# A change to a kernel

A Trainium2 kernel in raw Bass. Each change is traced through the code before it is run; then its result is given, and at the end why.

## The inputs

From the reference program:

~~~python
D_MODEL = 1024
BATCH = 1
SEQ = 256
DEPTH = 2
DEC_BATCH = 1
DEC_SEQ = 32
PAST_LEN = 512
CHUNK = 64
HEAD_DIM = 64
A_HEADS = 4
IDX_HEADS = 8
IDX_DIM = 32
TOPK_MAX = 256
B_GROUPS = 4
B_CHUNK = 128
C_HEADS = 4
D_HEADS = 4
BRANCH_WIDTH = 4 * HEAD_DIM
N_BRANCH = 4
D_FF = 2816
CONV_W = 3
Q_BLOCK = 128
ROPE_THETA = 10000.0
EPS = 1e-6
F_BIAS_INIT = 2.0
IN_SIZES = (A_HEADS * HEAD_DIM, A_HEADS * HEAD_DIM, A_HEADS * HEAD_DIM,
            IDX_HEADS * IDX_DIM, IDX_DIM, IDX_HEADS,
            B_GROUPS * HEAD_DIM, B_GROUPS * HEAD_DIM,
            C_HEADS * HEAD_DIM, C_HEADS * HEAD_DIM, C_HEADS * HEAD_DIM, C_HEADS,
            D_HEADS * HEAD_DIM, D_HEADS * HEAD_DIM, D_HEADS * HEAD_DIM)
IN_COLS = sum(IN_SIZES)
kernel_name = 'hybrid_streaming_encoder_step'
~~~

The reference program's inputs, by name, type and shape:

~~~text
x_prompt: float32 [1, 256, 1024]
x_sample: float32 [1, 32, 1024]
cache_a_k: float32 [2, 1, 512, 4, 64]
cache_a_v: float32 [2, 1, 512, 4, 64]
cache_a_kidx: float32 [2, 1, 512, 32]
cache_c_k: float32 [2, 1, 512, 4, 64]
cache_c_v: float32 [2, 1, 512, 4, 64]
cache_c_logf: float32 [2, 1, 512, 4]
cache_d_k: float32 [2, 1, 512, 4, 64]
cache_d_v: float32 [2, 1, 512, 4, 64]
state_ffn_conv: float32 [2, 1, 2, 5632]
c_prompt: float32 [1, 1024]
c_sample: float32 [1, 1024]
norm1_g: float32 [2, 1024]
norm2_g: float32 [2, 1024]
w_mod: float32 [2, 1024, 6144]
b_mod: float32 [2, 6144]
w_in: float32 [2, 1024, 3116]
f_bias: float32 [2, 4]
lnv_g: float32 [2, 256]
lnv_b: float32 [2, 256]
w_spatial: float32 [2, 4, 128, 128]
b_spatial: float32 [2, 4, 128]
w_branch: float32 [2, 4, 256, 1024]
w_gate: float32 [2, 1024, 4096]
b_gate: float32 [2, 4096]
w_out: float32 [2, 1024, 1024]
w_up: float32 [2, 1024, 5632]
w_conv: float32 [2, 3, 5632]
b_conv: float32 [2, 5632]
w_down: float32 [2, 2816, 1024]
final_g: float32 [1024]
~~~

## The kernel

This version passes the check below. Parts that the changes do not touch are left out, as marked.

~~~python
from contextlib import ExitStack
import concourse.bass as bass
from concourse import mybir
F32 = mybir.dt.float32
F32R = mybir.dt.float32r
ALU = mybir.AluOpType
ACT = mybir.ActivationFunctionType
X = mybir.AxisListType.X
P = 128
DM = 1024
DEPTH = 2
TP, TS = 256, 32
T = TP + TS
# ... lines 14 to 16 left out
IH = 8
IDX = 32
FF = 2816
KT = DM // P
FT = FF // P
# ... lines 22 to 27 left out
AQI, AKI, MISC, BU, BV, DQ, DK, DV, AQ, AK, AV, CQ, CK, CV = 0, 2, 3, 4, 6, 8, 10, 12, 14, 16, 18, 20, 22, 24
# ... lines 29 to 39 stand in the diff
MOD_A_PAIRS, MOD_PAIRS = MOD_A // 2, NMOD // 2
MOD_B_PAIRS = MOD_PAIRS - MOD_A_PAIRS
# ... lines 42 to 60 stand in the diff
    return KT * tile[1] + tile[2] - LATE if tile[0] == "branch" else -1
CHUNK0, TURN0 = [0], [0]
# ... lines 63 to 68 left out
LAST_GROUPS = {0: 2, 2: 5, 5: 8}
# ... lines 70 to 86 stand in the diff
        if a < e:
            parts.append((tile, a - CHUNK0[n], e - CHUNK0[n], a - KT * q))
    return parts
# ... lines 90 to 94 left out
def mod_step(n):
# ... lines 96 to 101 stand in the diff
C_ID, C_ONE = 0, P
C_EPS = 2 * P
C_QS = C_EPS + 8
EARLY_CONST = C_QS + 32
C_PA, C_PI, C_ADM, C_CAUSAL, C_STRICT, C_STRICT1, C_SPAT, C_NTRI, C_NONE, C_REP = (EARLY_CONST + P * i for i in range(10))
# ... lines 107 to 112 left out
NCONST = C_HALF + 2
# ... lines 114 to 116 left out
V_CB = V_CONV + 3 * 2 * FT
V_ST = V_CB + 2 * FT
V_FB = V_ST + 4 * FT
V_BS = V_FB + 1
NVEC = V_BS + 2 * P
M_MOD, M_G1, M_G2, NMV = 0, NMOD, NMOD + KT, NMOD + 2 * KT
N_PROJ_STORES = 10
CC = T + 2
GAP = 2 + TP
UPB, SILB, PRODB = 0, 4, 6
def encoder(nc, x_fm, mod_first, mod_vecs, c_fm, stream, vecs, consts, final_g, keys_t, vals, kidx_t, logf_past, w_sp_t,
            y_fm, o_proj, o_ki, o_vb, o_logf, o_conv):
    with ExitStack() as ctx:
        top = [0]
        def place(name, shape, dt, at=None):
# ... lines 132 to 142 left out
        raw, _, _ = place("raw", [P, RING, PIECE], F32)
        whi, _, _ = place("whi", [P, RING, PIECE], F32R)
        wlo, _, _ = place("wlo", [P, RING, PIECE], F32R)
        cst, _, _ = place("cst", [P, NCONST], F32)
        vec, _, _ = place("vec", [P, NVEC], F32)
# ... lines 148 to 153 left out
        proj, proj_at, proj_n = place("proj", [P, NIN, T], F32)
# ... lines 155 to 169 left out
        at = [gates_at]
# ... lines 171 to 178 left out
        scr = scratch("scr", [P, 2, T])
# ... lines 180 to 184 left out
        fl8 = scratch("fl8", [P, 2, T])
# ... lines 186 to 191 left out
        lf, _, _ = place("lf", [8, T], F32)
        small, _, _ = place("small", [P, 64], F32)
# ... lines 194 to 207 left out
        shifts, _, _ = place("shifts", [P, NI, 2], F32)
        ctx.enter_context(nc.sbuf_tensor("fence", [P, top[0] - base + 64], mybir.dt.uint8))
        ps = ctx.enter_context(nc.psum_tensor("ps", [P, 8, 512], F32))
# ... lines 211 to 214 left out
        def signal(name, n):
            per_layer[name] = n
            return sem(name)
        raw_loaded = [sem(f"raw_loaded{s}") for s in range(RING)]
        bank_free = [sem(f"bank_free{b}") for b in range(2)]
# ... lines 220 to 230 left out
        first_loaded = [sem(f"first_loaded{i}") for i in range(MOD_A_PAIRS)]
# ... lines 232 to 240 stand in the diff
        squared = signal("squared", 2 * KT)
# ... lines 242 to 247 left out
        hl_ready = signal("hl_ready", 2 * KT)
        uh_ready = signal("uh_ready", 2 * KT)
        ul_ready = signal("ul_ready", 2 * KT)
        in_scaled = signal("in_scaled", NI)
        up_scaled = signal("up_scaled", NU)
        up_shifted = signal("up_shifted", NU)
# ... lines 254 to 259 stand in the diff
        centred = signal("centred", 1)
# ... lines 261 to 304 left out
        weighted = signal("weighted", 3 * KT)
# ... lines 306 to 312 stand in the diff
# ... lines 313 to 325 left out
        def upto(l, signal, k=None):
            n = per_layer[signal.name]
            return l * n + ((n if k is None else k) + start_at.get(signal.name, 0))
# ... lines 329 to 349 stand in the diff
            return SILB + j if j < 2 else UPB + j
# ... lines 351 to 355 left out
        def _(sp):
            rounds = stream.rearrange("l (r s) p n -> l r s p n", s=2)
# ... lines 358 to 363 left out
            sp.dma_start(cst[:, 0:EARLY_CONST], consts[:, 0:EARLY_CONST]).then_inc(start_loaded, 16)
# ... lines 365 to 386 stand in the diff
                if l == 0:
                    sp.dma_start(cst[:, EARLY_CONST:], consts[:, EARLY_CONST:]).then_inc(consts_loaded, 16)
                    sp.dma_start(fg[:], final_g).then_inc(consts_loaded, 16)
                sp.wait_ge(bank_free[0], taken(l, 0))
                sp.wait_ge(bank_free[1], taken(l, 0))
                sp.wait_ge(mod_ready, upto(l, mod_ready, 0))
# ... lines 393 to 410 stand in the diff
# ... lines 411 to 422 left out
                    if q == piece_at(41) + 5:
                        sp.wait_ge(pv_done, upto(l, pv_done, 4))
                        sp.dma_start(kvk[:], keys_t[l, 0]).then_inc(kv_a_loaded, 16)
# ... lines 426 to 431 stand in the diff
                        sp.dma_start(o_ki[l], proj[0:IDX, AKI, :]).then_inc(proj_stored, 16)
                        sp.dma_start(o_vb[l, 0], proj[:, BV, TP:T]).then_inc(proj_stored, 16)
                        sp.dma_start(o_vb[l, 1], proj[:, BV + 1, TP:T]).then_inc(proj_stored, 16)
                        sp.dma_start(o_logf[l], lf[0:NH, :]).then_inc(proj_stored, 16)
# ... lines 436 to 442 stand in the diff
# ... lines 443 to 448 left out
        def _(pool):
            for s in (*bank_free, lo_ready, piece_done, tail_stored):
                pool.sem_inc(s, 1)
            for l in range(DEPTH):
# ... lines 453 to 456 left out
                def lows(a, b):
                    n = (b - a) // RING
                    if n:
                        with pool.Fori(0, n) as r:
                            for j in range(RING):
                                low(slot_for(l, a + j), r * RING + (a + j))
                    for q in range(a + n * RING, b):
                        low(slot_for(l, q), q)
# ... lines 465 to 470 left out
                def lows_and_norm(q, n, steps):
                    for pieces, a, b in steps:
                        lows(q, q + pieces)
                        q += pieces
                        norm_low(n, a, b)
                        pool.sem_inc(settled, 1)
                    return q
                if l == 0:
                    pool.wait_ge(hl_ready, upto(l, hl_ready, KT))
# ... lines 480 to 488 stand in the diff
            ident = cst[:, C_ID:C_ID + P]
# ... lines 490 to 516 left out
            for l in range(DEPTH):
# ... lines 518 to 524 left out
                def product(out, slot, wcols, terms, ready=None, before=0):
                    n = len(terms)
                    for i, (k, high, low) in enumerate(terms):
                        if ready is not None:
                            pe.wait_ge(ready, upto(l, ready, before + i + 1))
                        a, b = k * P * wcols[0] + wcols[1] * P, k * P * wcols[0] + wcols[1] * P + P
                        mm(out, whi[:, slot, a:b], high, start=(i == 0 and wcols[2]), stop=False)
                        mm(out, whi[:, slot, a:b], low, start=False, stop=False)
                        last = mm(out, wlo[:, slot, a:b], high, start=False, stop=(i == n - 1 and wcols[3]))
                    return last
# ... lines 535 to 539 left out
                def first_tile(out, slot, n):
                    product(out, slot, (1, 0, True, False), u_terms[n][0:4], ul_ready, (n - 2) * KT)
                    sum_squares(l, n)
                    return product(out, slot, (1, 0, False, True), u_terms[n][4:KT], ul_ready, (n - 2) * KT + 4)
# ... lines 544 to 557 left out
                def swap(n):
# ... lines 559 to 565 stand in the diff
                        pe.wait_ge(v_tok, upto(l, v_tok, 1))
# ... lines 567 to 578 stand in the diff
                       proj[r:r + 32, AKI, 0:(c + 1) * P], start=True, stop=True).then_inc(dots, 1)
# ... lines 580 to 768 left out
                def branch_tile(q):
# ... lines 770 to 773 left out
                    if j < 0:
# ... lines 775 to 782 stand in the diff
                               [(oh[:, 2 * i + k, 0:T], ol[:, 2 * i + k, 0:T]) for k in range(2)])
                for q, tile in enumerate(TILES):
                    if tile[0] == "branch":
# ... lines 786 to 791 left out
                    if l == 0 and t == 0:
# ... lines 793 to 795 left out
                        for k, high, low in h_terms:
                            pe.wait_ge(hl_ready, upto(l, hl_ready, k + 1))
                            for b in range(2):
                                i = product(ps[:, b, 0:T], b, (1, 0, k == 0, k == KT - 1), [(k, high, low)])
# ... lines 800 to 809 stand in the diff
                            i = product(o, slot_for(l, q), (1, 0, True, True), u_terms[1])
                        i.then_inc(piece_done, 1)
# ... lines 812 to 828 stand in the diff
                    if t == 8:
                        pe.wait_ge(w_read, upto(l, w_read))
                        mm(ps[:, 7, 32:32 + IH], cst[0:TS, C_REP:C_REP + P], small[0:TS, 32:40], start=True, stop=True).then_inc(w_spread, 1)
# ... lines 832 to 890 left out
                    if t == mod_step(MOD_PAIRS - 1) + 1 and l + 1 < DEPTH:
# ... lines 892 to 900 stand in the diff
                    if convolved_tiles is not None:
# ... lines 902 to 921 stand in the diff
                    k0 = 0
                    t = DOWN_TILE + m
# ... lines 924 to 934 stand in the diff
            pe.wait_ge(squared, upto(DEPTH, squared, 0))
            mm(ps[:, 7, 0:T], cst[:, C_ONE:C_ONE + P], work[:, KT - 1, :], start=False, stop=True).then_inc(sums_ready, 1)
        @block.scalar
        def _(act):
# ... lines 939 to 950 left out
            for l in range(DEPTH):
                def in_order(ins, at=0):
                    count[0] += 1
                    ins.then_inc(act_own, 1)
                    act.wait_ge(act_own, count[0] + at)
                def high(q):
                    slot = slot_for(l, q)
                    act.wait_ge(raw_loaded[slot], loaded(l, q))
                    if l or q >= RING:
                        act.wait_ge(piece_done, upto(l, piece_done, done(q - RING)))
                    else:
                        act.wait_ge(piece_done, upto(l, piece_done, 0))
                    A(whi[:, slot, :], raw[:, slot, :], ACT.Copy).then_inc(hi_ready, 1)
                def high_in_loop(r, q, k, step):
                    slot = slot_for(l, q)
                    act.wait_ge(raw_loaded[slot], loaded(l, q, r * (16 * step // RING)))
                    act.wait_ge(piece_done, upto(l, piece_done, r * step + k))
# ... lines 968 to 974 stand in the diff
# ... lines 975 to 987 left out
                def norm_high(n, a, b):
                    h, src, w = (hh, work, T) if n == 1 else (oh, hup, CC)
# ... lines 990 to 1001 stand in the diff
                        high(q)
                    norm_high(1, 0, KT)
                else:
# ... lines 1005 to 1007 left out
                    for t in range(NI):
                        take_scaled(t)
# ... lines 1010 to 1017 stand in the diff
                    act.wait_ge(piece_done, upto(l, piece_done, q + 1))
# ... lines 1019 to 1111 left out
                for q, tile in enumerate(TILES):
# ... lines 1113 to 1115 left out
                    if tile[0] == "branch":
# ... lines 1117 to 1124 left out
                            relu(n)
# ... lines 1126 to 1133 stand in the diff
                        act.wait_ge(centred, upto(l, centred))
                        A(scr[:], proj[:, BV:BV + 2, :], ACT.Square).then_inc(centred_squared, 1)
                    if t == 13:
                        act.wait_ge(var_ready, upto(l, var_ready))
                        in_order(A(rstd[:], ps[:, 7, 0:T], ACT.Ln, scale=1.0 / 256, bias=eps))
                        A(rstd[:], rstd[:], ACT.Exp, scale=-0.5).then_inc(b_guess, 1)
# ... lines 1140 to 1146 stand in the diff
                        act.wait_ge(vb_turned, upto(l, vb_turned))
# ... lines 1148 to 1182 left out
                        sigmoid(*BULK[t])
# ... lines 1184 to 1200 stand in the diff
                nc.scalar.preload_act_table_set("silu_and_others")
                def shift_up(j):
                    act.wait_ge(up_scaled, upto(l, up_scaled, j + 1))
                    for g, (a, n) in enumerate(((2, TP), (4 + TP, TS))):
                        o = ps[:, up_bank(j), a:a + n]
                        i = A(o, o, ACT.Identity, bias=shifts[:, j, g:g + 1])
# ... lines 1207 to 1213 stand in the diff
                    if r is None and p == 0:
# ... lines 1215 to 1218 left out
                    if r is not None or p >= 1:
                        product_high(p - 1, 1 - odd)
# ... lines 1221 to 1227 stand in the diff
                    if g == 1 and (r is not None or p >= 2):
                        act.wait_ge(product_ready, upto(l, product_ready, p - 1))
                    act.wait_ge(state_in, upto(l, state_in, p * 2 + (g + 1)))
                    bank = up_bank(u) if r is None and p == 0 else UPB + u
                    A(conv[:, u, :], ps[:, bank, 2:2 + CC], ACT.Identity, scale=vec[:, at(V_CONV + 2 * 2 * FT + g * FT)],
                      bias=vec[:, at(V_CB + g * FT)])
# ... lines 1234 to 1258 left out
                def square_down(m):
                    square(m, DOWN_TILE + m)
                    if l + 1 < DEPTH:
                        u_high(1, m)
# ... lines 1263 to 1272 stand in the diff
            act.wait_ge(fin[2], 1)
            A(rstd[:], rstd[:], ACT.Exp, scale=-0.5).then_inc(fin[3], 1)
        @block.vector
        def _(dve):
# ... lines 1277 to 1341 left out
            for l in range(DEPTH):
                def in_order(ins, at=0):
                    count[0] += 1
                    ins.then_inc(dve_own, 1)
                    dve.wait_ge(dve_own, count[0] + at)
# ... lines 1347 to 1352 left out
                def normed(n, a, b):
                    half = [ps[:, bank, 2:2 + T] for bank in (6, 2 if n == 1 else 1)]
                    at = (n - 1) * KT
                    for k in range(a, b + 1):
# ... lines 1357 to 1360 left out
                        if k > a:
                            dve.wait_ge(x_scaled, upto(l, x_scaled, at + k))
# ... lines 1363 to 1369 stand in the diff
                    else:
                        V.tensor_scalar(shifts[:, j, :], gap, scale, None, ALU.mult)
# ... lines 1372 to 1378 stand in the diff
                                                   x[:, m, a:b], ALU.mult, ALU.add)
                    i.then_inc(bank_free[tile % 2], 1)
# ... lines 1381 to 1409 left out
                else:
# ... lines 1411 to 1417 stand in the diff
                def rotate(n):
# ... lines 1419 to 1424 stand in the diff
# ... lines 1425 to 1560 left out
                for tile in TILES:
                    if tile[0] == "branch":
# ... lines 1563 to 1571 left out
                    if t == 5:
                        dve.wait_ge(vecs_loaded, upto(l, vecs_loaded))
                        rotate(0)
# ... lines 1575 to 1585 stand in the diff
# ... lines 1586 to 1609 left out
                    if t == 14:
# ... lines 1611 to 1614 left out
                        for j in range(2):
# ... lines 1616 to 1623 stand in the diff
                        in_order(V.tensor_tensor_scan(fcum[:, 0:TP], ones8(TP), lf[:, 0:TP], 0.0, ALU.mult, ALU.add))
# ... lines 1625 to 1702 left out
                dve.wait_ge(merged_l, upto(l, merged_l))
# ... lines 1704 to 1710 stand in the diff
                    dve.wait_ge(bank_free[b], taken(l, DOWN_TILE // 2))
                V.memset(ps[:, 0:2, 0:2], 0.0).then_inc(pads_ready, 1)
# ... lines 1713 to 1719 stand in the diff
                def convolve(p, odd, g):
# ... lines 1721 to 1726 left out
                    up = ps[:, up_bank(u) if isinstance(p, int) and p == 0 else UPB + u, :]
# ... lines 1728 to 1734 stand in the diff
                    V.scalar_tensor_tensor(conv[:, u, :], up[:, 0:CC], w[0], conv[:, u, :], ALU.mult, ALU.add).then_inc(convolved, 1)
# ... lines 1736 to 1746 left out
                def pair(p, odd, first=False):
# ... lines 1748 to 1751 left out
# ... lines 1752 to 1758 stand in the diff
# ... lines 1759 to 1767 left out
                if l + 1 < DEPTH:
# ... lines 1769 to 1775 stand in the diff
# ... lines 1776 to 1794 left out
    for at, width in ((C_PA, HD), (C_PI, IDX)):
        half = width // 2
# ... lines 1797 to 1809 left out
        half = width // 2
# ... lines 1811 to 1838 left out
    stream = np.zeros((DEPTH, NPIECE, P, PIECE), np.float32)
# ... lines 1840 to 1843 left out
    at = np.concatenate([[0], np.cumsum(widths)])
# ... lines 1845 to 1865 left out
        stream[l] = np.concatenate([s[:NIN], mod[l, MOD_A:], mod[(l + 1) % DEPTH, :MOD_A], s[NIN:]])
# ... lines 1867 to 1902 left out
    lf = split(r["o_logf"].transpose(0, 2, 1))
# ... lines 1904 to 1908 left out
~~~

## The check

Each version is built for the chip and then run in the instruction-level simulator with its race detector on. The run must end, and the outputs must be finite and agree with the reference within bounds. A version can fail by a data race, a semaphore race, a deadlock, NaN or inf, wrong values, a read of memory that it has not written, or a refusal by the build. The simulator fills memory that was never written with NaN and refuses most reads of bytes that still belong to an earlier tile.

## Change 1, to the kernel above

~~~diff
--- before.py
+++ after.py
@@ -29,11 +29,12 @@
 NIN = 26
 ROPED = (AQI, AQI + 1, AKI, AQ, AQ + 1, AK, AK + 1)
 ROPED_EARLY = 3
-SWAP_AT = {4: (0, 1), 6: (2,), 22: (3,), 24: (4,), 26: (5,), 28: (6,)}
+SWAP_AT = {4: (0, 1), 5: (2,), 22: (3,), 24: (4,), 26: (5,), 28: (6,)}
 SWAP_BANK = (4, 3, 4, 4, 4, 4, 4)
 DOT_BANKS = (2, 3, 4, 6)
 MOD_BANK = 5
 FROW, WROW = 0, 32
+F_AT, W_AT = 64, 96
 PIECE = 1024
 NMOD = 48
 MOD_A = 16
@@ -42,19 +43,20 @@
 MOD_BLOCKS = NMOD // 4
 Q_IN, Q_GATE, Q_BRANCH, Q_OUT, Q_UP = 0, 26, 58, 66, 74
 Q_DOWN = Q_UP + 2 * FT
+S_OUT, S_UP, S_DOWN = Q_OUT - 1, Q_UP - 1, Q_DOWN - 1
 DOWN_SPLIT = (8, 7, 7)
 BR_BANKS = (2, 3, 4, 6, 7)
 IN_CHUNKS = ((0, 1), (1, 3), (3, 5), (5, 7), (7, 8), (8, 8))
 UP_CHUNKS = ((0, 2), (2, 5), (5, 8))
 BRANCHES = (1, 3, 2, 0)
 NB = len(BRANCHES)
-LATE = KT * (NB - 2) + 4
-TILES = [("in", t) for t in range(NIN)]
+LATE = KT * (NB - 2) + 5
+TILES = [("in", t) for t in range(NIN) if t != AKI]
 for _b in range(NB):
     for _m in range(KT):
         TILES.append(("gate", _b, _m))
         if _b == NB - 1 and _m >= 4:
-            TILES += [("branch", _g // KT, _g % KT) for _g in range(LATE + 3 * (_m - 4), LATE + 3 * (_m - 3))]
+            TILES += [("branch", _g // KT, _g % KT) for _g in range(LATE - 1 + 3 * (_m - 4), LATE - 1 + 3 * (_m - 3))]
         elif _b:
             TILES.append(("branch", _b - 1, _m))
 def late(tile):
@@ -70,17 +72,21 @@
 MERGED_AT = (2, 3, 6, 7, 4, 5, 0, 1)
 def slot_of(tile):
     return tile[1] if tile[0] == "in" else NIN + KT * tile[1] + tile[2]
-def stream_of(q):
-    return q if q < NIN else NMOD + q
+def in_no(t):
+    return TILES.index(("in", t))
 def gate_no(g):
     return TILES.index(("gate", g // KT, g % KT))
 def branch_no(g):
     return TILES.index(("branch", g // KT, g % KT))
 def piece_at(slot):
-    return slot if slot < NIN else CHUNK0[gate_no(slot - NIN)] // KT
+    return in_no(slot) if slot < NIN else CHUNK0[gate_no(slot - NIN)] // KT
 def parts_of(q):
-    if not NIN <= q < Q_OUT:
-        return [(("piece", q), 0, KT, 0)]
+    if q >= S_OUT:
+        return [(("piece", NMOD + q + 1), 0, KT, 0)]
+    if TILES[q] == ("in", MISC):
+        return [(("half", AKI), 0, 0, 0), (("half", MISC), 0, 0, 1)]
+    if TILES[q][0] == "in":
+        return [(("piece", TILES[q][1]), 0, KT, 0)]
     parts = []
     for n, tile in enumerate(TILES):
         a, e = max(CHUNK0[n], KT * q), min(CHUNK0[n + 1], KT * (q + 1))
@@ -96,6 +102,7 @@
     return 8 + 2 * n + (n >= MOD_B_PAIRS)
 NSPLIT = Q_DOWN + KT * 3
 NPIECE = NMOD + NSPLIT
+NSTEP = NSPLIT - 1
 RING = 4
 AHEAD = 3
 NI, NU = 6, 4
@@ -232,9 +239,9 @@
         c_loaded, x_loaded = sem("c_loaded"), sem("x_loaded")
         mod_loaded = signal("mod_loaded", 2 * 16 * MOD_PAIRS)
         mod_read = signal("mod_read", MOD_PAIRS)
-        hi_ready = signal("hi_ready", NSPLIT)
-        lo_ready = signal("lo_ready", NSPLIT)
-        piece_done = signal("piece_done", NSPLIT + 24)
+        hi_ready = signal("hi_ready", NSTEP)
+        lo_ready = signal("lo_ready", NSTEP)
+        piece_done = signal("piece_done", NSTEP + 24)
         rows_taken = signal("rows_taken", 2)
         rows_turned = signal("rows_turned", 2)
         mod_ready = signal("mod_ready", 2)
@@ -254,6 +261,9 @@
         swapped = signal("swapped", 7)
         roped = signal("roped", 7)
         w_turned = signal("w_turned", 1)
+        ki_turned = signal("ki_turned", 1)
+        ki_spread = signal("ki_spread", 1)
+        f_moved = signal("f_moved", 1)
         w_read = signal("w_read", 1)
         gelued = signal("gelued", 1)
         mean_ready = signal("mean_ready", 1)
@@ -306,7 +316,7 @@
         merged = signal("merged", KT)
         merged_h = signal("merged_h", KT)
         merged_l = signal("merged_l", KT)
-        late_added = signal("late_added", 4)
+        late_added = signal("late_added", 3)
         pads_ready = signal("pads_ready", 2)
         state_in = signal("state_in", 2 * FT)
         tap_ready = signal("tap_ready", 2 * FT)
@@ -329,21 +339,21 @@
         def taken(l, tiles):
             return l * TILES2 + (tiles + 1)
         def slot_for(l, piece):
-            return (l * NSPLIT + piece) % RING
+            return (l * NSTEP + piece) % RING
         def loaded(l, piece, more=0):
-            at = l * NSPLIT + piece
-            return more + 16 * sum(len(parts_of(n % NSPLIT)) for n in range(at % RING, at + 1, RING))
+            at = l * NSTEP + piece
+            return more + 16 * sum(len(parts_of(n % NSTEP)) for n in range(at % RING, at + 1, RING))
         def mod_pairs(l):
             return MOD_PAIRS if l + 1 < DEPTH else MOD_B_PAIRS
         act_own, dve_own = sem("act_own"), sem("dve_own")
         def done(q):
             if q < 0:
                 return q + 1
-            if q >= Q_OUT:
+            if q >= S_OUT:
                 return q + 1 + 24
             return last_tile(q) + 1
         def split_at(n):
-            return [q for q in range(AHEAD, Q_OUT + AHEAD) if max(done(q - RING), 0) == n]
+            return [q for q in range(AHEAD, S_OUT + AHEAD) if max(done(q - RING), 0) == n]
         def branch_bank(n):
             return TURN0[n] % 2 if late(TILES[n]) < 0 else BR_BANKS[late(TILES[n]) % len(BR_BANKS)]
         def up_bank(j):
@@ -365,22 +375,23 @@
             sp.dma_start(mvec[:], mod_vecs[:, 0:DEPTH * NMV]).then_inc(start_loaded, 16)
             load_first(8, MOD_A)
             for l in range(DEPTH):
-                def load(pair, slot):
-                    for j in range(2):
-                        sp.dma_start(raw[:, slot + j, :], rounds[l, pair, j]).then_inc(raw_loaded[slot + j], 16)
                 def load_piece(q):
                     slot = slot_for(l, q)
                     if l or q >= RING:
                         sp.wait_ge(lo_ready, upto(l, lo_ready, q - RING + 1))
                     for tile, a, e, c in parts_of(q):
                         o = raw[:, slot, c * P:(c + e - a) * P]
-                        if tile[0] == "branch":
+                        if tile[0] == "half":
+                            halves = lambda ap: ap.rearrange("p (k h n) -> p k h n", k=KT, h=2)
+                            sp.dma_start(halves(raw[:, slot, :])[:, :, c, :],
+                                         halves(stream[l, tile[1]])[:, :, 0, :]).then_inc(raw_loaded[slot], 16)
+                        elif tile[0] == "branch":
                             w = stream[l, NMOD + NIN + 4 * KT + 2 * BRANCHES[tile[1]] + tile[2] // 4]
                             n = tile[2] % 4 * P
                             sp.dma_start(o.rearrange("p (k n) -> p k n", n=P),
                                          w.rearrange("p (k n) -> p k n", k=2)[:, a:e, n:n + P]).then_inc(raw_loaded[slot], 16)
                         else:
-                            w = stream[l, stream_of(q) if tile[0] == "piece" else NMOD + NIN + KT * BRANCHES[tile[1]] + tile[2]]
+                            w = stream[l, tile[1] if tile[0] == "piece" else NMOD + NIN + KT * BRANCHES[tile[1]] + tile[2]]
                             sp.dma_start(o, w[:, a * P:e * P]).then_inc(raw_loaded[slot], 16)
                 for q in range(RING if l == 0 else 2 * RING):
                     load_piece(q)
@@ -393,18 +404,20 @@
                 sp.dma_start(vec[:], vecs[l]).then_inc(vecs_loaded, 16)
                 sp.dma_start(wsp[:], w_sp_t[l]).then_inc(vecs_loaded, 16)
                 sp.dma_start(lfp[:], logf_past[l]).then_inc(vecs_loaded, 16)
-                def split_rounds(a, b, at):
-                    with sp.Fori(0, (b - a) // 2) as r:
-                        for i in range(2):
-                            sp.wait_ge(lo_ready, upto(l, lo_ready, r * 4 + 2 * (a + i) - 2))
-                            load(r * 2 + at // 2 + a + i, slot_for(l, 2 * (a + i)))
+                def out_rounds():
+                    with sp.Fori(0, (NSTEP - S_OUT) // 4) as r:
+                        for q in (S_OUT, S_OUT + 2):
+                            sp.wait_ge(lo_ready, upto(l, lo_ready, r * 4 + (q - 2)))
+                            for j in range(2):
+                                slot = slot_for(l, q + j)
+                                sp.dma_start(raw[:, slot, :], rounds[l, r * 2 + (NMOD + q + 1) // 2, j]).then_inc(raw_loaded[slot], 16)
                 def load_mod(n):
                     sp.wait_ge(mod_read, upto(l, mod_read, n))
                     sp.dma_start(mraw[:], rounds[l, NIN // 2 + n].rearrange("s p n -> p s n")).then_inc(mod_loaded, 32)
                 after = {piece_at(mod_step(n)) + 6: n + 1 for n in range(mod_pairs(l) - 1)}
                 stores = dict(enumerate((AK, AV, CK, CV, DK, DV)))
                 first_store = piece_at(33) + 6
-                for q in range(RING, Q_OUT):
+                for q in range(RING, S_OUT):
                     if l == 0 or q >= 2 * RING:
                         load_piece(q)
                     if q == 5:
@@ -426,6 +439,7 @@
                         sp.dma_start(kvv[:], vals[l, 0]).then_inc(kv_a_loaded, 16)
                     if q == first_store:
                         sp.wait_ge(roped, upto(l, roped))
+                        sp.wait_ge(ki_spread, upto(l, ki_spread))
                         sp.wait_ge(f_ready, upto(l, f_ready))
                         sp.sem_inc(settled, 1)
                         sp.wait_ge(vb_ready, upto(l, vb_ready))
@@ -436,7 +450,7 @@
                     if 0 <= q - first_store < 6:
                         t = stores[q - first_store]
                         sp.dma_start(o_proj[l, q - first_store], proj[:, t:t + 2, :]).then_inc(proj_stored, 16)
-                split_rounds(Q_OUT // 2, NSPLIT // 2, NMOD)
+                out_rounds()
                 sp.wait_ge(tap_ready, upto(l, tap_ready))
                 sp.dma_start(o_conv[l], tail[:].rearrange("p t s c -> p t (s c)")).then_inc(tail_stored, 16)
             for k in range(0, KT, 2):
@@ -480,9 +494,9 @@
                     q = Q_IN + 2
                 else:
                     q = lows_and_norm(Q_IN + AHEAD, 1, ((3, 0, 1), (1, 1, 4), (1, 4, KT)))
-                lows(q, Q_UP + AHEAD)
-                q = lows_and_norm(Q_UP + AHEAD, 2, ((2, 0, 3), (1, 3, KT)))
-                lows(q, NSPLIT + (AHEAD if l + 1 < DEPTH else 0))
+                lows(q, S_UP + AHEAD)
+                q = lows_and_norm(S_UP + AHEAD, 2, ((2, 0, 3), (1, 3, KT)))
+                lows(q, NSTEP + (AHEAD if l + 1 < DEPTH else 0))
         @block.tensor
         def _(pe):
             mm = nc.tensor.matmul
@@ -559,7 +573,8 @@
                     t = ROPED[n]
                     if l + n == 0:
                         pe.wait_ge(consts_loaded, 16 * 2)
-                    pe.wait_ge(bank_free[t % 2], taken(l, t // 2 + 1))
+                    i = in_no(MISC if t == AKI else t)
+                    pe.wait_ge(bank_free[i % 2], taken(l, i // 2 + 1))
                     if n == 2:
                         pe.wait_ge(roped, upto(l, roped, 1))
                     elif n == 3:
@@ -567,12 +582,16 @@
                     elif n > 3:
                         pe.wait_ge(roped, upto(l, roped, n))
                     perm = C_PI if n < ROPED_EARLY else C_PA
+                    if t == AKI:
+                        mm(ps[0:IDX, SWAP_BANK[n], 0:T], cst[0:IDX, perm:perm + IDX], proj[0:IDX, MISC, :], start=True,
+                           stop=True).then_inc(swapped, 1)
+                        return
                     mm(ps[:, SWAP_BANK[n], 0:T], cst[:, perm:perm + P], proj[:, t, :], start=True, stop=True).then_inc(swapped, 1)
                 def index_dots(n):
                     c, h = n // IH, n % IH
                     j, r = h // 4, 32 * (h % 4)
                     if n == 0:
-                        pe.wait_ge(roped, upto(l, roped, ROPED_EARLY))
+                        pe.wait_ge(ki_spread, upto(l, ki_spread))
                     elif n >= 4:
                         pe.wait_ge(scored, upto(l, scored, n - 3))
                     mm(ps[:, DOT_BANKS[n % 4], 0:(c + 1) * P], proj[r:r + 32, AQI + j, c * P:(c + 1) * P],
@@ -775,8 +794,8 @@
                         pe.wait_ge(bank_free[TURN0[q] % 2], taken(l, TURN0[q] // 2))
                     elif j == 0:
                         pe.wait_ge(ol_ready, upto(l, ol_ready))
-                    elif j - len(BR_BANKS) >= 4:
-                        pe.wait_ge(merged_l, upto(l, merged_l, j - len(BR_BANKS) - 3))
+                    elif j - len(BR_BANKS) >= 3:
+                        pe.wait_ge(merged_l, upto(l, merged_l, j - len(BR_BANKS) - 2))
                     elif j >= len(BR_BANKS):
                         pe.wait_ge(late_added, upto(l, late_added, j - len(BR_BANKS) + 1))
                     mixer_tile(q, ps[:, branch_bank(q), 0:T],
@@ -800,10 +819,10 @@
                                 if k == KT - 1:
                                     i.then_inc(piece_done, 1)
                         continue
-                    if l and t < NI:
+                    if l and q < NI:
                         pe.wait_ge(lo_ready, upto(l, lo_ready, q + 1))
-                        pe.wait_ge(bank_free[t % 2], taken(l, t // 2))
-                        o = ps[:, t % 2, 0:CC]
+                        pe.wait_ge(bank_free[q % 2], taken(l, q // 2))
+                        o = ps[:, q % 2, 0:CC]
                         if t == 0:
                             i = first_tile(o, slot_for(l, q), 1)
                         else:
@@ -812,17 +831,20 @@
                     else:
                         pe.wait_ge(bank_free[TURN0[q] % 2], taken(l, TURN0[q] // 2))
                         mixer_tile(q, ps[:, TURN0[q] % 2, 0:T], [(hh[:, k, 0:T], hl[:, k, 0:T]) for k in range(KT)],
-                                   hl_ready if l and t == NI else None)
+                                   hl_ready if l and q == NI else None)
                     if TILES[q + 1:q + 2] and TILES[q + 1][0] == "branch" and late(TILES[q + 1]) < 0:
                         branch_tile(q + 1)
                     for n in SWAP_AT.get(t, ()):
                         swap(n)
                     if t == 6:
-                        pe.wait_ge(bank_free[MISC % 2], taken(l, MISC // 2 + 1))
+                        pe.wait_ge(bank_free[in_no(MISC) % 2], taken(l, in_no(MISC) // 2 + 1))
                         for b, (a, n) in enumerate(((0, P), (P, P), (TP, TS))):
-                            i = mm(ps[0:n, 7, 8 * b:8 * b + IH], proj[WROW:WROW + IH, MISC, a:a + n],
-                                   ident[WROW:WROW + IH, WROW:WROW + IH], start=True, stop=True)
+                            i = mm(ps[0:n, 7, 8 * b:8 * b + IH], proj[W_AT:W_AT + IH, MISC, a:a + n],
+                                   ident[W_AT:W_AT + IH, W_AT:W_AT + IH], start=True, stop=True)
                         i.then_inc(w_turned, 1)
+                    if t == 7:
+                        pe.wait_ge(roped, upto(l, roped, ROPED_EARLY))
+                        mm(ps[:, 3, 0:T], cst[0:IDX, C_REP:C_REP + P], proj[0:IDX, AKI, :], start=True, stop=True).then_inc(ki_turned, 1)
                     if 8 <= t < 12:
                         for n in range(4 * (t - 8), 4 * (t - 7)):
                             index_dots(n)
@@ -892,9 +914,9 @@
                         mod_turn(MOD_BANK, MOD_A_PAIRS // 2, upto(l, rows_taken, 2))
                 for m in range(KT):
                     t = OUT_TILE + m
-                    pe.wait_ge(lo_ready, upto(l, lo_ready, Q_OUT + m + 1))
+                    pe.wait_ge(lo_ready, upto(l, lo_ready, S_OUT + m + 1))
                     pe.wait_ge(bank_free[t % 2], taken(l, t // 2))
-                    product(ps[:, t % 2, 0:T], slot_for(l, Q_OUT + m), (1, 0, True, True), merged_terms,
+                    product(ps[:, t % 2, 0:T], slot_for(l, S_OUT + m), (1, 0, True, True), merged_terms,
                             merged_l if m == 0 else None).then_inc(piece_done, 1)
                 def up_piece(slot, q, bank, convolved_tiles, ready=None):
                     pe.wait_ge(lo_ready, upto(l, lo_ready, q + 1))
@@ -902,20 +924,20 @@
                         pe.wait_ge(convolved, upto(l, convolved, convolved_tiles))
                     product(ps[:, bank, 2:2 + CC], slot, (1, 0, True, True), up_terms, ready, KT).then_inc(piece_done, 1)
                 for j in range(NU):
-                    pe.wait_ge(lo_ready, upto(l, lo_ready, Q_UP + j + 1))
+                    pe.wait_ge(lo_ready, upto(l, lo_ready, S_UP + j + 1))
                     o = ps[:, up_bank(j), 2:2 + CC]
                     if j == 0:
                         pe.wait_ge(pads_ready, upto(l, pads_ready, 1))
-                        i = first_tile(o, slot_for(l, Q_UP), 2)
+                        i = first_tile(o, slot_for(l, S_UP), 2)
                     else:
-                        i = product(o, slot_for(l, Q_UP + j), (1, 0, True, True), u_terms[2])
+                        i = product(o, slot_for(l, S_UP + j), (1, 0, True, True), u_terms[2])
                     i.then_inc(piece_done, 1)
                 pe.wait_ge(pads_ready, upto(l, pads_ready, 2))
                 for j in range(4):
-                    up_piece(slot_for(l, Q_UP + j), Q_UP + 4 + j, UPB + j, j + 1 if j >= 2 else None, hl_ready if j == 0 else None)
+                    up_piece(slot_for(l, S_UP + j), S_UP + 4 + j, UPB + j, j + 1 if j >= 2 else None, hl_ready if j == 0 else None)
                 with pe.Fori(0, 2 * FT // 4 - 2) as r:
                     for j in range(4):
-                        up_piece(slot_for(l, Q_UP + j), r * 4 + (Q_UP + 8 + j), UPB + j, r * 4 + (j + 5))
+                        up_piece(slot_for(l, S_UP + j), r * 4 + (S_UP + 8 + j), UPB + j, r * 4 + (j + 5))
                 pe.wait_ge(convolved, upto(l, convolved, 2 * FT - 2))
                 pe.sem_inc(settled, 1)
                 for m in range(KT):
@@ -924,11 +946,11 @@
                     pe.wait_ge(bank_free[t % 2], taken(l, t // 2))
                     for c in range(3):
                         n = 3 * m + c
-                        pe.wait_ge(lo_ready, upto(l, lo_ready, Q_DOWN + n + 1))
+                        pe.wait_ge(lo_ready, upto(l, lo_ready, S_DOWN + n + 1))
                         if m == 0:
                             pe.wait_ge(fal_ready, upto(l, fal_ready, k0 + DOWN_SPLIT[c]))
                         terms = [(k, fah[:, k0 + k, :], fal[:, k0 + k, :]) for k in range(DOWN_SPLIT[c])]
-                        product(ps[:, t % 2, 0:CC], slot_for(l, Q_DOWN + n), (1, 0, c == 0, c == 2), terms).then_inc(piece_done, 1)
+                        product(ps[:, t % 2, 0:CC], slot_for(l, S_DOWN + n), (1, 0, c == 0, c == 2), terms).then_inc(piece_done, 1)
                         k0 += DOWN_SPLIT[c]
             pe.wait_ge(squares_added, upto(DEPTH, squares_added, -1))
             mm(ps[:, 7, 0:T], cst[:, C_ONE:C_ONE + P], work[:, 0, :], start=True, stop=False)
@@ -968,7 +990,7 @@
                     A(whi[:, slot, :], raw[:, slot, :], ACT.Copy).then_inc(hi_ready, 1)
                 def split_pieces(a, b):
                     for q in range(a, b):
-                        if q + AHEAD < NSPLIT + (AHEAD if l + 1 < DEPTH else 0):
+                        if q + AHEAD < NSTEP + (AHEAD if l + 1 < DEPTH else 0):
                             high(q + AHEAD)
                 def u_shift(n):
                     u = oh if n == 1 else hh
@@ -990,12 +1012,13 @@
                     for k in range(a, b):
                         act.wait_ge(h_scaled, upto(l, h_scaled, (n - 1) * KT + k + 1))
                         A(h[:, k, 0:w], src[:, k, :], ACT.Copy).then_inc(hh_ready, 1)
-                def take_scaled(t):
-                    act.wait_ge(in_scaled, upto(l - 1, in_scaled, t + 1))
+                def take_scaled(q):
+                    t = TILES[q][1]
+                    act.wait_ge(in_scaled, upto(l - 1, in_scaled, q + 1))
                     for g, (a, b, c) in enumerate(((0, TP, 0), (TP, T, TP + 2))):
-                        i = A(proj[:, t, a:b], ps[:, t % 2, c:c + b - a], ACT.Identity, scale=cst[:, C_QS + t:C_QS + t + 1],
-                              bias=shifts[:, t, g:g + 1])
-                    i.then_inc(bank_free[t % 2], 1)
+                        i = A(proj[:, t, a:b], ps[:, q % 2, c:c + b - a], ACT.Identity, scale=cst[:, C_QS + t:C_QS + t + 1],
+                              bias=shifts[:, q, g:g + 1])
+                    i.then_inc(bank_free[q % 2], 1)
                 if l == 0:
                     root(1)
                     for q in range(AHEAD):
@@ -1010,8 +1033,8 @@
                         if t + 2 < NI:
                             high(AHEAD + t + 2)
                         norm_high(1, *IN_CHUNKS[t])
-                def take_proj(t, bank):
-                    act.wait_ge(piece_done, upto(l, piece_done, t + 1))
+                def take_proj(q, t, bank):
+                    act.wait_ge(piece_done, upto(l, piece_done, q + 1))
                     A(proj[:, t, :], ps[:, bank, 0:T], ACT.Copy, scale=cst[:, C_QS + t:C_QS + t + 1]).then_inc(bank_free[bank], 1)
                 def take_gate(q, b, m):
                     g, t = KT * b + m, TURN0[q]
@@ -1126,8 +1149,8 @@
                     if t in (13, 15):
                         relu(2 * IH + (t - 13) // 2)
                     if t == 8:
-                        act.wait_ge(bank_free[0], taken(l, (BV + 2) // 2))
-                        act.wait_ge(bank_free[1], taken(l, (BV + 2) // 2))
+                        for i in range(2):
+                            act.wait_ge(bank_free[i], taken(l, (in_no(BV + 2) + 1 - i) // 2))
                         A(proj[:, BU:BU + 4, :], proj[:, BU:BU + 4, :], ACT.Gelu_apprx_tanh).then_inc(gelued, 1)
                         exp_and_log()
                     if t == 12:
@@ -1140,7 +1163,8 @@
                     if t == 14:
                         fx = fl8[0:8, 0, :]
                         act.wait_ge(vecs_loaded, upto(l, vecs_loaded))
-                        in_order(A(fx, proj[FROW:FROW + 8, MISC, :], ACT.Abs, bias=vec[0:8, V_FB:V_FB + 1]))
+                        act.wait_ge(f_moved, upto(l, f_moved))
+                        in_order(A(fx, fl8[0:8, 1, :], ACT.Abs, bias=vec[0:8, V_FB:V_FB + 1]))
                         in_order(A(fx, fx, ACT.Exp, scale=-1.0))
                         A(fx, fx, ACT.Ln, bias=1.0).then_inc(f_log, 1)
                     if t == 17:
@@ -1184,17 +1208,17 @@
                     if t == 33:
                         act.wait_ge(f_ready, upto(l, f_ready))
                     if tile[0] == "in":
-                        if l == 0 or t >= NI:
-                            take_proj(t, t % 2)
+                        if l == 0 or q >= NI:
+                            take_proj(q, t, q % 2)
                     else:
                         take_gate(q, *tile[1:])
+                high(S_OUT + AHEAD)
                 act.wait_ge(merged_l, upto(l, merged_l))
-                high(Q_OUT + AHEAD)
                 u_shift(2)
                 for m in range(KT):
                     square(m, OUT_TILE + m)
                     u_high(2, m)
-                    high(Q_OUT + m + 1 + AHEAD)
+                    high(S_OUT + m + 1 + AHEAD)
                     if m == 3:
                         exp_and_log()
                 root(2)
@@ -1207,7 +1231,7 @@
                     i.then_inc(up_shifted, 1)
                 for j in range(3):
                     shift_up(j)
-                    high(Q_UP + AHEAD + 1 + j)
+                    high(S_UP + AHEAD + 1 + j)
                     norm_high(2, *UP_CHUNKS[j])
                 def up_pair(p, odd, r=None):
                     up_tile(p, odd, 0, r)
@@ -1221,7 +1245,7 @@
                 def up_tile(p, odd, g, r):
                     u = 2 * odd + g
                     if r is not None:
-                        q = Q_UP + 2 * odd + 4 + g + AHEAD
+                        q = S_UP + 2 * odd + 4 + g + AHEAD
                         high_in_loop(r, q, done(q - RING), RING)
                     at = (lambda base: bass.ds(p + base, 1)) if not isinstance(p, int) else \
                         (lambda base: slice(p + base, p + base + 1))
@@ -1263,10 +1287,10 @@
                     else:
                         in_order(A(x[:, m, :], x[:, m, :], ACT.Copy, scale=fg[:, m:m + 1]))
                 for m in range(KT):
-                    split_pieces(Q_DOWN + 3 * m, Q_DOWN + 3 * m + 2)
+                    split_pieces(S_DOWN + 3 * m, S_DOWN + 3 * m + 2)
                     if m:
                         square_down(m - 1)
-                    split_pieces(Q_DOWN + 3 * m + 2, Q_DOWN + 3 * m + 3)
+                    split_pieces(S_DOWN + 3 * m + 2, S_DOWN + 3 * m + 3)
                 square_down(KT - 1)
             act.wait_ge(sums_ready, upto(DEPTH, sums_ready, 1))
             A(rstd[:], ps[:, 7, 0:T], ACT.Ln, scale=1.0 / DM, bias=eps).then_inc(fin[2], 1)
@@ -1363,7 +1387,7 @@
                             affine(n, k - 1, half[(k - 1) % 2])
                 def scale_tile(t, bank, at, scale):
                     dve.wait_ge(piece_done, upto(l, piece_done, done(t)))
-                    j = t if t < Q_OUT else t - Q_UP
+                    j = t if t < S_OUT else t - S_UP
                     gap = ps[:, bank, at + TP:at + TP + 2]
                     if scale is None:
                         V.tensor_copy(shifts[:, j, :], gap)
@@ -1372,7 +1396,7 @@
                     for a, b, c in ((0, TP, at), (TP, T, at + TP + 2)):
                         o = ps[:, bank, c:c + b - a]
                         i = V.tensor_tensor(o, o, rstd[:, a:b], ALU.mult)
-                    i.then_inc(in_scaled if t < Q_OUT else up_scaled, 1)
+                    i.then_inc(in_scaled if t < S_OUT else up_scaled, 1)
                 def add_back(m, tile, gate_at, cols):
                     for g, ((a, b), c) in enumerate(zip(((0, TP), (TP, T)), cols)):
                         i = V.scalar_tensor_tensor(x[:, m, a:b], ps[:, tile % 2, c:c + b - a], mod[:, gate_at + m, g:g + 1],
@@ -1411,7 +1435,7 @@
                     dve.wait_ge(rstd_guess, upto(l, rstd_guess, 1))
                     newton(in_order, DM)
                     for t in range(NI):
-                        scale_tile(t, t % 2, 0, cst[:, C_QS + t:C_QS + t + 1])
+                        scale_tile(t, t % 2, 0, cst[:, C_QS + TILES[t][1]:C_QS + TILES[t][1] + 1])
                         if t == 0:
                             in_order(V.tensor_copy(ps[:, 7, 0:T], rstd[:]))
                         normed(1, *IN_CHUNKS[t])
@@ -1419,6 +1443,12 @@
                     t, b = ROPED[n], SWAP_BANK[n]
                     cos, sin = (C_COSI, C_SINI) if n < ROPED_EARLY else (C_COSA, C_SINA)
                     dve.wait_ge(swapped, upto(l, swapped, n + 1))
+                    if t == AKI:
+                        k = slice(0, IDX)
+                        V.tensor_tensor(ps[k, b, 0:T], ps[k, b, 0:T], cst[k, sin:sin + T], ALU.mult)
+                        in_order(V.tensor_tensor(scr[k, n % 2, :], proj[k, MISC, :], cst[k, cos:cos + T], ALU.mult))
+                        V.tensor_tensor(proj[k, AKI, :], ps[k, b, 0:T], scr[k, n % 2, :], ALU.add).then_inc(roped, 1)
+                        return
                     V.tensor_tensor(ps[:, b, 0:T], ps[:, b, 0:T], cst[:, sin:sin + T], ALU.mult)
                     in_order(V.tensor_tensor(scr[:, n % 2, :], proj[:, t, :], cst[:, cos:cos + T], ALU.mult))
                     V.tensor_tensor(proj[:, t, :], ps[:, b, 0:T], scr[:, n % 2, :], ALU.add).then_inc(roped, 1)
@@ -1575,11 +1605,14 @@
                         rotate(1)
                     if t == 7:
                         dve.wait_ge(w_turned, upto(l, w_turned))
-                        V.tensor_copy(small[:, 16:32], ps[:, 7, 0:16])
-                        V.tensor_copy(small[0:TS, 32:40], ps[0:TS, 7, 16:24]).then_inc(w_read, 1)
+                        V.tensor_scalar(small[:, 16:32], ps[:, 7, 0:16], (IDX * IH) ** -0.5, None, ALU.mult)
+                        V.tensor_scalar(small[0:TS, 32:40], ps[0:TS, 7, 16:24], (IDX * IH) ** -0.5, None, ALU.mult).then_inc(w_read, 1)
                         dve.wait_ge(w_read, upto(l, w_read))
+                    if t == 6:
+                        rotate(2)
                     if t == 7:
-                        rotate(2)
+                        dve.wait_ge(ki_turned, upto(l, ki_turned))
+                        V.tensor_copy(proj[:, AKI, :], ps[:, 3, 0:T]).then_inc(ki_spread, 1)
                         V.tensor_tensor(wsp[:], wsp[:], cst[:, C_SPAT:C_SPAT + P].unsqueeze(1).broadcast_to([P, 4, P]), ALU.mult).then_inc(spatial_masked, 1)
                     if 9 <= t < 13:
                         for n in range(4 * (t - 9), 4 * (t - 8)):
@@ -1616,8 +1649,11 @@
                             i = V.tensor_scalar(proj[:, BV + j, :], proj[:, BV + j, :], vec[:, V_LG + j:V_LG + j + 1],
                                                 vec[:, V_LB + j:V_LB + j + 1], ALU.mult, ALU.add)
                         i.then_inc(vb_ready, 1)
+                    if t == 12:
+                        V.tensor_copy(fl8[0:8, 1, :], proj[F_AT:F_AT + 8, MISC, :]).then_inc(f_moved, 1)
                     if t == 15:
-                        in_order(V.tensor_scalar(lf[:], proj[FROW:FROW + 8, MISC, :], vec[0:8, V_FB:V_FB + 1], 0.0, ALU.add, ALU.min))
+                        dve.wait_ge(f_moved, upto(l, f_moved))
+                        in_order(V.tensor_scalar(lf[:], fl8[0:8, 1, :], vec[0:8, V_FB:V_FB + 1], 0.0, ALU.add, ALU.min))
                         dve.wait_ge(f_log, upto(l, f_log))
                         ones8 = lambda n: cst[0:8, C_ONE:C_ONE + 1].broadcast_to([8, n])
                         in_order(V.tensor_tensor(lf[:], lf[:], fl8[0:8, 0, :], ALU.subtract))
@@ -1704,7 +1740,7 @@
                 V.memset(hup[:, :, TP:TP + 2], 0.0)
                 V.memset(ps[:, 2:6, 0:2], 0.0).then_inc(pads_ready, 1)
                 for m in range(KT):
-                    dve.wait_ge(piece_done, upto(l, piece_done, done(Q_OUT + m)))
+                    dve.wait_ge(piece_done, upto(l, piece_done, done(S_OUT + m)))
                     add_back(m, OUT_TILE + m, 16, (0, TP))
                     u_low(2, m, OUT_TILE + m)
                 for b in range(2):
@@ -1713,7 +1749,7 @@
                 dve.wait_ge(rstd_guess, upto(l, rstd_guess, 2))
                 newton(in_order, DM)
                 for j in range(3):
-                    scale_tile(Q_UP + j, up_bank(j), 2, None)
+                    scale_tile(S_UP + j, up_bank(j), 2, None)
                     if j == 0:
                         in_order(V.tensor_copy(ps[:, 7, 0:T], rstd[:]))
                     normed(2, *UP_CHUNKS[j])
@@ -1728,7 +1764,7 @@
                     if isinstance(p, int) and 2 * p + g < NU:
                         dve.wait_ge(up_shifted, upto(l, up_shifted, 2 * p + g + 1))
                     else:
-                        dve.wait_ge(piece_done, upto(l, piece_done, p * 2 + (done(Q_UP) + g)))
+                        dve.wait_ge(piece_done, upto(l, piece_done, p * 2 + (done(S_UP) + g)))
                     V.tensor_copy(up[:, GAP:GAP + 2], vec[:, state]).then_inc(state_in, 1)
                     dve.wait_ge(tap_ready, upto(l, tap_ready, p * 2 + (g + 1)))
                     conv_link(V.scalar_tensor_tensor(conv[:, u, :], up[:, 1:1 + CC], w[1], conv[:, u, :], ALU.mult, ALU.add))
@@ -1752,7 +1788,7 @@
                     if not first:
                         product_low(p - 1, 1 - odd)
                 convolve(0, 0, 0)
-                scale_tile(Q_UP + 3, up_bank(3), 2, None)
+                scale_tile(S_UP + 3, up_bank(3), 2, None)
                 convolve(0, 0, 1)
                 pair(1, 1)
                 with dve.Fori(0, FT // 2 - 1) as r:
@@ -1769,7 +1805,7 @@
                     dve.wait_ge(mod_ready, upto(l, mod_ready, 2))
                     norm_scale(in_order, 0, KT, slice((l + 1) * NMV + M_G1, (l + 1) * NMV + M_G1 + KT))
                 for m in range(KT):
-                    dve.wait_ge(piece_done, upto(l, piece_done, done(Q_DOWN + 3 * m + 2)))
+                    dve.wait_ge(piece_done, upto(l, piece_done, done(S_DOWN + 3 * m + 2)))
                     add_back(m, DOWN_TILE + m, 40, (0, TP + 2))
                     if l + 1 < DEPTH:
                         u_low(1, m, DOWN_TILE + m)
~~~

### Trace

1. The diff, in order.
- Constants: the `AKI` tile leaves `TILES`; `F_AT`=64, `W_AT`=96; swap 2 moves to t=5; `LATE` goes 20 to 21; `S_*` = `Q_*`−1; `NSTEP`=141.
- `parts_of`, `load_piece`: piece 2 is two "half" DMAs.
- Semaphores: `hi_ready`, `lo_ready`, `piece_done` sized by `NSTEP`; new `ki_turned`, `ki_spread`, `f_moved`; `late_added` 4 to 3.
- SP: `out_rounds`, and a `ki_spread` wait before the stores.
- Pool: limits renamed.
- PE: swap, dots, late branch waits, `q` for `t`, `w_turned` rows 96..103, a spread matmul into bank 3.
- ACT: `take_scaled`, `take_proj`, gelu waits, Abs source, `high(S_OUT + AHEAD)` before the `merged_l` wait.
- DVE: `scale_tile`, an `AKI` branch in `rotate`, w scaled while copied, spread copy, `f_moved` copy.

2. Counts. In tiles are 25, gates 32, branches 32: 89. In chunks of KT=8, with two per branch as `range(2)` in the mixer terms suggests: 200+256+64=520=65·8, so `S_OUT`=65 is exact. `done(q)`=q+1+24 past it: piece 65 gives 90, right after 89 tiles. `piece_done` per layer is 141+24=165, and the last piece 140 gives 165. Consistent.

3. Turn parity. Does removing one in tile flip every later bank? Turned tiles were 26+32+20=78; now 25+32+21=78. Branch 20 became early (`late` = 16+4−21 = −1). The tile list still starts its triples at `LATE - 1`=20, so the order is unchanged and PE issues branch 20 directly after gate (3,4) through `late(TILES[q + 1]) < 0`. The parity holds after branch 20.

4. Late branches. j runs 0..10 for branches 21..31; 21..23 are additions (3, matching `late_added`), 24..31 are merges (8). j=5,6,7 reuse the banks of j=0,1,2 and wait `late_added` 1,2,3. j=8 reuses j=3, the first merge, and waits `merged_l` 8−5−2=1; j=10 waits 3. Each wait names the right occupant. DVE's consumer of these is in left-out lines.

5. Loading. For piece 2, `halves` views 1024 as 8×2×64; part c=0 takes `AKI` columns 0..63 into output rows 0..63, c=1 takes `MISC` columns 0..63 into rows 64..127. So ki is at rows 0..31, f at 64+0, w at 64+32=96: `F_AT` and `W_AT` agree. Both DMAs add 16 to one slot semaphore; `loaded` counts `len(parts_of)`=2, so the wait is for the full 32, and a partial sum satisfies nobody. The reload of that slot waits for `lo_ready`.
 Before the branch on "half", `o = raw[:, slot, c * P:(c + e - a) * P]` makes an empty slice (0:0 and 128:128). It is never used by an instruction; whether the builder objects to forming it is not printed. It stays a small risk.

6. Rings. `NSTEP`%4=1, so layer 1 starts at slot 1. `slot_for`, `loaded` and the `upto` of `hi_ready` and `lo_ready` use the same 141. Layer 1 piece 0 waits `lo_ready` 141−3=138, that is piece 137, slot 1: the same slot. `out_rounds`: (141−65)//4=19 trips; q=65 reads round (48+66)//2=57, j=0, piece 114=NMOD+66; last trip q=67, r=18, round 94, j=1, piece 189, the last of 190. Its wait r·4+q−2 covers q+1−RING+1. Closed.

7. In tiles. q 0..5 are slots 0,1,3,4,5,6. PE uses `ps[:, q % 2]`, DVE `scale_tile(q, q%2)` with `C_QS + TILES[t][1]`, ACT `take_scaled` the same bank with `shifts[:, q]`. From q=6 on, `take_proj` waits `piece_done` q+1. Gelu at t=8: `in_no(8)`=7; bank 0 needs (8)//2=4 frees (q 0,2,4,6), bank 1 needs 7//2=3 (q 1,3,5). These are ACT's own earlier takes, so the waits are met.

8. ki rope. PE at t=5: i=`in_no(MISC)`=2, waits bank 0 `taken(l, 2)`, the freeing of q=2; then `roped` 1, since bank 4 held swap 0. DVE `rotate(0)` at t=5 needs only swap 0 from t=4, so there is no cycle. `rotate(2)` at t=6 waits `swapped` 3, and so also sees ACT's `MISC` write through PE. Its operands all start at partition 0, with at most one tensor from PSUM per instruction. The scratch product is waited on by `in_order` before its use.

9. Spread. PE t=7 waits `roped` 3, so `rotate(1)` has left bank 3 and rows 0..31 of `AKI` are written. The matmul is [32,128] by [32,T], 288 columns, one bank. DVE waits `ki_turned` before overwriting `AKI` and increments `ki_spread`; `index_dots(0)` waits it, and PE already saw `roped` 3 for `AQI`. Could dots 1 in bank 3 meet the copy? They follow the `ki_spread` wait. Rows 32..127 of `AKI` are written by the copy before any dot reads them. SP stores `o_ki` after `ki_spread`. In layer 1 the DVE write must follow that store; ACT's own wait for it is in left-out lines and would reach DVE through `bank_free` and `swapped`.

10. w. Lhs and identity both start at row 96, a legal row tile. The added factor (256)^-0.5 replaces a row scale that should have sat at rows 32..39 of the `C_QS` column for `MISC`; the host line is left out. Rows 32..39 now hold unused columns, and w at rows 96..103 would be unscaled, so scaling it on DVE fits.

11. f. DVE at t=12 copies rows 64..71 to `fl8[0:8, 1, :]`, a single input, so its shift of partitions is no two-input quadrant case. ACT waits `f_moved` at t=14 and DVE at t=15. Could ACT's wait lock up? The copy stands at DVE t=12, before any printed DVE wait on ACT's t=14 work. Does something else use slot 1 of `fl8` between? The two-slot buffer's other users are left out; no printed line writes slot 1. In layer 1 the writer follows layer 0's `f_log`, which DVE waited for. ACT's gate writes over scratch wait `f_ready`.

12. `high(68)` before `merged_l`: it waits `piece_done` done(64)=89, all branches. PE's last branch needs `merged_l` 3 and piece 64, whose split was issued inside the loop. SP loads piece 68 after `lo_ready` 65, also earlier work. No printed wait points back at ACT.

13. Weighing. Counts, slots and banks agree, and no fault follows from the printed lines. The riskiest new access is the spread copy into `AKI` through bank 3, closed by `ki_turned` and `ki_spread`. Residual risks are the empty slice, `fl8` slot 1 and unseen uses of t parity. The forecast is a pass.

Verdict before the run: it passes the check (chance of passing: 77 in 100).

### Result

The version deadlocked.

~~~text
DeadlockException: Deadlock detected!
simulate(): machine quiescent with 15 timeline(s) still parked — deadlock:
  Core 0: DVE waits for PE, PE waits for DVE.
  The program has branches, so an instruction said to be still to come may never run.
  Core 0: DVE is stuck at I-11098 (TensorScalarPtr, kernel.py:1395): piece_done (Sem130) is 171 and must be >= 172. PE I-4581 (Matmult, kernel.py:547) would add 1, but comes 25 instructions after I-4555, where PE is stuck; 127 more instructions would add to it.
  Core 0: PE is stuck at I-4555 (Matmult, kernel.py:586): roped (Sem148) is 7 and must be >= 8. DVE I-11106 (TensorTensor, kernel.py:1454) would add 1, but comes 6 instructions after I-11098, where DVE is
~~~

## Trying a fix

The message puts DVE in `scale_tile`, waiting for `piece_done` 172, and PE in `swap`, waiting for `roped` 8. With Pool's start increment, 172 is 165 + 1 + 6: layer 1's sixth in tile, q=5. And 8 is 7 + 1: layer 1's `rotate(0)`, the wait `n == 2`. `AKI` has left `TILES`, so t=5 is q=4, and `SWAP_AT`'s `5: (2,)` places swap 2 before q=5's product. DVE reaches `rotate(0)` only after its loop over `NI`=6 tiles, which needs that product. Layer 0 has no such loop. Swap 2 must follow q=5, which is t=6. Moving it there keeps the `roped` wait that protects bank 4, and puts it ahead of `w_turned` writing bank 7. The message is cut after "DVE is". The other printed swaps need no move.

~~~diff
--- before.py
+++ after.py
@@ -30,5 +30,5 @@
 ROPED = (AQI, AQI + 1, AKI, AQ, AQ + 1, AK, AK + 1)
 ROPED_EARLY = 3
-SWAP_AT = {4: (0, 1), 5: (2,), 22: (3,), 24: (4,), 26: (5,), 28: (6,)}
+SWAP_AT = {4: (0, 1), 6: (2,), 22: (3,), 24: (4,), 26: (5,), 28: (6,)}
 SWAP_BANK = (4, 3, 4, 4, 4, 4, 4)
 DOT_BANKS = (2, 3, 4, 6)
~~~

PE now issues all six scaled tiles before it waits for `roped` 8, so DVE can leave its loop and rotate. `rotate(2)` at t=6 needs swap 2 from PE's t=6, and PE's t=7 wait for the third rotation comes later, so no cycle returns. Counts are unchanged. The `roped` wait also orders the bank 7 write after the norm. Remaining risks are later layer 1 code that never ran and left-out users of `fl8`; a pass is likely. Chance of passing: 85 in 100.

The patched version passed the check.

The run confirms that moving swap 2 behind q=5 lets both layers finish and that no second fault shows in the simulator; the patched version was not run on a chip. The patch cures the fault. It gives up the swap's earlier place, one tile sooner. Choosing the place by layer, `t=5` in layer 0 alone, would be another mend; no run tested it.

## Why change 1 failed

The deciding rule comes from the code: two in-order streams must not each stop at a wait for an increment that the other issues only after its own such wait. What comes before an increment in its own stream counts as much as that increment's own waits.

Before the change, `AKI` was still a tile and swap 2 stood at t=6, behind all the scaled tiles, so its `roped` wait could always be met.

A chip would hang as well. The Trainium skill's page on hangs lists unsatisfiable semaphore waits as a cause, and TensorE pulls only LDWEIGHTS ahead.

The trace in hindsight. Step 8 went wrong. It says `rotate(0)` "needs only swap 0 from t=4, so there is no cycle". It checked what `rotate(0)` itself waits for, not what precedes it on DVE in layer 1.

The printed code showed that: `scale_tile` waits on `piece_done` for every t in `range(NI)`, ahead of the tile loop. Step 7 had already listed q 0 to 5 as slots 0, 1, 3, 4, 5, 6. Joining the two facts puts tile 6 after `swap(2)` on PE and before `rotate(0)` on DVE.

Step 13's claim that no fault follows from the printed lines falls with it. Steps 11 and 12 asked the cycle question for ACT's waits, and step 8 did not carry it into layer 1. The empty slice of step 5 and the `fl8` slot of step 11 were named as risks. Both stay in the patched version, which met the check with them.

To carry over. When a wait is moved to an earlier tile on one engine, trace in every layer branch what the engine that satisfies it must finish first, including loops that run before the tile loop. Compare the last tile those loops need with the tile at which the moved wait now stands.
